# A change to a kernel

A Trainium2 kernel in raw Bass. Each change is traced through the code before it is run; then its result is given, and at the end why.

## The inputs

From the reference program:

~~~python
D_MODEL = 1024
BATCH = 1
SEQ = 256
DEPTH = 1
D_MIX = D_MODEL
D_CONV = D_MIX // 2
CONV_GROUPS = 8
D_GLA = D_MIX - D_CONV
GLA_HEADS = 4
HEAD_V = D_GLA // GLA_HEADS
HEAD_K = HEAD_V // 2
D_GLA_K = GLA_HEADS * HEAD_K
GATE_RANK = 16
GATE_NORMALIZER = 16.0
CHUNK = 64
D_FF = 2816
CONV_WIDTH = 3
EPS = 1e-6
SPLIT_SIZES = (D_CONV, D_CONV, D_CONV,
               D_GLA_K, D_GLA_K, D_GLA, D_GLA,
               GATE_RANK, GATE_RANK)
D_IN = sum(SPLIT_SIZES)
DEPTH_2 = 2
HEAD_DIM = 64
N_HEADS_TOTAL = D_MODEL // HEAD_DIM
N_HEADS_FOX = N_HEADS_TOTAL // 2
N_HEADS_SB = N_HEADS_TOTAL - N_HEADS_FOX
N_HEADS_SWA = N_HEADS_TOTAL
N_KV_SWA = max(1, N_HEADS_SWA // 8)
WINDOW = 128
Q_BLOCK = 128
ROPE_THETA = 500000.0
ROPE_DIM = HEAD_DIM // 4
D_FF_2 = ((8 * D_MODEL // 3 + 127) // 128) * 128
N_EXPERTS = 8
TOP_K = 2
D_FF_EXPERT = 7 * D_MODEL // 2
D_PLE = 256
LN_EPS = 1e-5
N_EVEN = (DEPTH_2 + 1) // 2
N_ODD = DEPTH_2 // 2
DEEPNORM_ALPHA = (2.0 * DEPTH_2) ** 0.25
def setup_inputs(seed=0):
    out = dict(first_inputs(seed))
    for name, value in second_inputs(seed + 1).items():
        if name != "x":
            out[name + "_2"] = value
    return out
def setup_inputs(seed=0):
    import zlib
    import numpy as np
    out = dict(_drawn_inputs(seed))
    spreads = {}
    factors = {'gate_bias_fwd': 3.655, 'gate_bias_bwd': 3.135, 'c_sinks_2': 7.821, 'router_b_2': 6.476}
    for name, (base, spread) in spreads.items():
        noise = np.random.default_rng([zlib.crc32(name.encode()), seed]).standard_normal(out[name].shape)
        drawn = base * np.exp(spread * noise) if base else spread * noise
        out[name] = jnp.asarray(drawn.astype(out[name].dtype))
    for name, factor in factors.items():
        out[name] = (out[name] * factor).astype(out[name].dtype)
    return out
~~~

## The kernel

This version passes the check below. Parts that the changes do not touch are left out, as marked.

~~~python
from contextlib import ExitStack
import concourse.bass as bass
from concourse import mybir
ALU = mybir.AluOpType
ACT = mybir.ActivationFunctionType
F32 = mybir.dt.float32
F32R = mybir.dt.float32r
I32 = mybir.dt.int32
U32 = mybir.dt.uint32
AX_X = mybir.AxisListType.X
P = 128
SEQ, D = 256, 1024
NT = SEQ // P
KD = D // P
# ... lines 15 to 18 left out
GLA_HEADS, HEAD_K, HEAD_V, GLA_CHUNK, RANK = 4, 64, 128, 64, 16
N_GK = GLA_HEADS * HEAD_K
C_GB, C_GC, C_GV, C_Q, C_K, C_V, C_GO, C_LR = 0, 512, 1024, 1536, 1792, 2048, 2560, 3072
D_IN = 3104
# ... lines 23 to 28 left out
FOX_W = N_AB * DH
AB_IN = 6 * FOX_W + N_AB
AB_QA, AB_KA, AB_VA, AB_FA = 0, FOX_W, 2 * FOX_W, 3 * FOX_W
# ... lines 32 to 36 left out
N_EXP, D_EXP, D_PLE = 8, 3584, 256
KE = D_EXP // P
ITEMS = N_EXP + 3
ALPHA = 4.0 ** 0.25
SB_SETS = 3
# ... lines 42 to 48 stand in the diff
        step = min(k, CHUNK // n) if n < NB else CHUNK // NB
        return (n0, n, [(k0, min(step, k - k0), m) for k0 in range(0, k, step)])
    def project(m, k, n):
        return [wide(m, k, n0, min(NB, n - n0)) for n0 in range(0, n, NB)]
    def gated(m):
        out = []
        for n0 in range(0, D_FF, NB):
            n = min(NB, D_FF - n0)
            out += [wide(m, KD, n0, n), wide(m, KD, D_FF + n0, n)]
        return out
    def ple(i):
# ... lines 60 to 66 stand in the diff
        ("ple0", ple(0)),
        ("qkv", project(w["qkv"], KD, SWA_IN)), ("c_out", project(w["c_out"], KD, D)),
        ("moe", []), ("ple1", ple(1)),
# ... lines 70 to 74 left out
def build(nc, a, out, upto="end"):
    weights = dict(
        w_in=a["w_in"][0], w_out=a["w_out"][0], w_up=a["w_up"][0], w_down=a["w_down"][0],
        ab_in=a["ab_w_in_2"][0], ab_out=a["ab_w_out_2"][0], ffn_up=a["ffn_w_gate_up_2"][0],
        ffn_down=a["ffn_w_down_2"][0], qkv=a["c_w_qkv_2"][0], c_out=a["c_w_out_2"][0],
# ... lines 80 to 83 left out
    stop = len(N_STREAM) if upto == "end" else N_STREAM.index(upto) + 1
    plan = weight_plan(weights)[:stop]
    live = set(N_STREAM[:stop])
    phase, chunk0 = {}, {}
    c = b = 0
    for name, blocks in plan:
        phase[name], chunk0[name] = [], c
        for n0, n, pieces in blocks:
            phase[name].append((b, c, n0, n, pieces))
# ... lines 93 to 95 left out
    LOOPS = {"w_in": (3, 2 * NB), "ab_in": (3, 2 * NB), "w_up": (5, NB), "ffn_up": (5, NB)}
    with ExitStack() as ctx:
# ... lines 98 to 118 left out
        def S(name):
            if name not in sems:
                sems[name] = ctx.enter_context(nc.semaphore(name))
            return sems[name]
# ... lines 123 to 143 left out
        route_i = sb("route_i", [P, 4], I32)
# ... lines 145 to 148 left out
        (p0, logd, tmp0, cum, e1, e2, e3, qk0, conv_w, gate_w, dec, ss8) = layout(
            at_phase, ("p0", [P, NT, D_IN], F32), ("logd", [P, NT, NB], F32), ("tmp0", [P, NT, NB], F32),
            ("cum", [P, 4, SEQ], F32), ("e1", [P, 4, SEQ], F32), ("e2", [P, 4, SEQ], F32),
            ("e3", [P, 4, SEQ], F32), ("qk0", [P, 4, SEQ], F32), ("conv_w", [P, 3, D_HALF], F32),
            ("gate_w", [2 * RANK + 1, 2 * N_GK], F32), ("dec", [P, 4, 4], F32), ("ss8", [P, 3, 8], F32))
        o_logd = at_phase + nbytes([P, NT, D_IN])
        (kout, st, lrt) = layout(
            o_logd, ("kout", [P, NT, NB], F32),
            ("st", [P, 2, 2, 2 * NT, P], F32),
            ("lrt", [2 * RANK + 1, SEQ], F32))
# ... lines 159 to 163 left out
        (p1, qk1, pt, stick, mask_fox, neg_head, ct, fbias, lf, cq, smx, mask_sb, keep_sb) = layout(
            at_phase, ("p1", [P, NT, AB_IN], F32), ("qk1", [P, 8, SEQ], F32), ("pt", [P, 2, SCW], F32),
            ("stick", [P, SB_SETS, 2, SCW], F32), ("mask_fox", [P, SCW], F32), ("neg_head", [P, N_AB, P], F32),
            ("ct", [P, SEQ], F32), ("fbias", [P, N_AB], F32), ("lf", [P, 3, NT, N_AB], F32),
            ("cq", [P, NT, N_AB], F32), ("smx", [P, 6, NT, N_AB], F32), ("mask_sb", [P, SCW], F32),
            ("keep_sb", [P, SCW], F32))
# ... lines 170 to 179 left out
        (xn_hi, xn_lo, xg_hi, xg_lo, mh_hi, mh_lo, mg, mh, rw) = layout(
            at_phase, ("xn_hi", [P, NT, D], F32R), ("xn_lo", [P, NT, D], F32R), ("xg_hi", [P, KD, P], F32R),
            ("xg_lo", [P, KD, P], F32R), ("mh_hi", [P, KE, P], F32R), ("mh_lo", [P, KE, P], F32R),
            ("mg", [P, NB], F32), ("mh", [P, 2, NB], F32), ("rw", [P, KD, N_EXP], F32))
# ... lines 184 to 186 left out
        psum = ctx.enter_context(nc.psum_tensor("psum", [P, 8, NB], F32))
        acc = [[psum[:, 2 * s + t, :] for t in range(NT)] for s in range(2)]
        scr = psum[:, 4:8, :]
# ... lines 190 to 206 left out
        def split_loop(eng, name, body, me=None, unroll=False):
            bl = phase[name]
            if name in LOOPS and not unroll:
                trips, _ = LOOPS[name]
                with eng.Fori(0, trips) as i:
# ... lines 212 to 224 left out
        def wait_used(eng, c, r=0):
            eng.wait_ge(S("w_used"), RING + c + RING * r)
        def wait_evacuated(eng, bb, r=0):
            eng.wait_ge(S(f"acc_free{bb % 2}"), bb // 2 + 2 + r)
        def last_block(name):
# ... lines 230 to 239 stand in the diff
                sp.dma_start(x[:, t, :], a["x"][0, t * P:(t + 1) * P, :]).then_inc(S(f"x_landed{t}"), 16)
            def load(k, r, src, nk, n):
# ... lines 242 to 244 left out
            def loads(name, r0=0):
                def body(blocks, r):
                    for _, cc, n0, n, ps in blocks:
                        for i, (k0, nk, m) in enumerate(ps):
# ... lines 249 to 255 stand in the diff
                    k = N_BEFORE_MOE
                    for j in range(MOE_PAIRS):
# ... lines 258 to 268 left out
                with sp.Fori(0, N_EXP) as i:
                    expert(i, i * R_ITEM)
                sp.wait_ge(S("routed"), 1)
                n_items = sp.value_load(route_i[0:1, 3:4], min_val=N_EXP, max_val=ITEMS)
                for j in range(ITEMS - N_EXP):
                    with sp.If(n_items > N_EXP + j):
                        e = sp.value_load(route_i[0:1, j:j + 1], min_val=0, max_val=N_EXP - 1)
                        expert(e, (N_EXP + j) * R_ITEM)
                    sp.end_ifs()
                if "ple1" in live:
                    loads("ple1", n_items * R_ITEM)
# ... lines 280 to 292 left out
        def _(pool):
# ... lines 294 to 312 left out
            pool.dma_start(rb_row[:], a["router_b_2"].broadcast_to([P, N_EXP])).then_inc(S("rb_landed"), 16)
            pool.memset(gate_w[:], 0.0)
# ... lines 315 to 320 left out
            for src, r, cc in (("gate_up_fwd", 0, 0), ("gate_up_bwd", RANK, N_GK)):
                pool.dma_start(gate_w[r:r + RANK, cc:cc + N_GK], a[src][0]).then_inc(S("gate_w_landed"), 16)
            for src, cc in (("gate_bias_fwd", 0), ("gate_bias_bwd", N_GK)):
                pool.dma_start(gate_w[2 * RANK:2 * RANK + 1, cc:cc + N_GK], a[src]).then_inc(S("gate_w_landed"), 16)
# ... lines 325 to 327 left out
            keep(tri_fwd[:], [[1, P]], 0, -1)
            keep(tri_bwd[:], [[-1, P]], 0, 1)
# ... lines 330 to 336 stand in the diff
            ya = y[:, :, 0:D_HALF]
            one(pool.tensor_tensor(gc, gc, gv, ALU.mult))
# ... lines 339 to 344 left out
            for dst, tap in ((ya, 2), (gv, 0), (gc, 1)):
                for t in range(NT):
                    pool.tensor_tensor(dst[:, t, :], dst[:, t, :], conv_w[:, tap, :], ALU.mult)
            one(None)
            one(pool.tensor_tensor(gv, gv, gc, ALU.add))
            one(pool.tensor_tensor(ya, ya, gv, ALU.add))
            pool.tensor_tensor(ya, ya, p0[:, :, C_GB:C_GB + D_HALF], ALU.mult).then_inc(S("ya_ready"), 1)
# ... lines 352 to 357 stand in the diff
                gain_row(3)
            if "ab_in" in live:
                for i in (4, 5):
                    gain_row(i)
                wait_phase_evacuated(pool, "w_down")
# ... lines 363 to 374 left out
            if "ffn_up" in live:
                for i in (6, 7):
                    gain_row(i)
            if "qkv" in live:
# ... lines 379 to 388 left out
                keep(mask_swa[:, P:SCW], [[1, SEQ]], -1, -1, NEG)
                pool.drain().then_inc(S("swa_mask_ready"), 1)
# ... lines 391 to 398 stand in the diff
            for s in range(2):
                act.sem_inc(S(f"acc_free{s}"), 1)
            def copy(o, i, func=ACT.Copy, **kw):
                return act.activation(o, i, func, **kw)
# ... lines 403 to 406 left out
            def round_to(c, r=0):
                while me.chunk < (c if me.looping else min(c, me.cap)):
                    round_chunk(me.chunk, r, CHUNK if me.looping else width[me.chunk])
                    me.chunk += 1
# ... lines 411 to 413 left out
            def operand(m):
                for j in range(4):
                    act.wait_ge(S("t_ready"), 4 * m + j + 1)
                    copy(xt_hi[:, 4 * (j % 2):4 * (j % 2) + 4, (j // 2) * P:(j // 2 + 1) * P],
                         scr[:, j, :].rearrange("p (k n) -> p k n", n=P)).then_inc(S("xt_hi_ready"), 1)
            def evacuate(name, dst):
                def body(blocks, r):
                    for bb, cc, n0, n, ps in blocks:
                        round_to(cc + len(ps) + 2, r)
                        wait_used(act, cc + len(ps), r)
                        for t in range(NT):
                            i = copy(dst[:, t, sl(ncol(name, n0, r), n)], acc[bb % 2][t][:, 0:n])
                        i.then_inc(S(f"acc_free{bb % 2}"), 1)
                split_loop(act, name, body, me)
            def log_sigmoid_tail(o, z):
                copy(o, z, ACT.Abs)
                act.drain()
                copy(o, o, ACT.Exp, scale=-1.0)
                act.drain()
                return copy(o, o, ACT.Ln, bias=1.0)
            def squares(name):
                for bb, cc, n0, n, ps in phase[name]:
                    round_to(cc + len(ps) + 2)
                    wait_used(act, cc + len(ps))
                    for t in range(NT):
                        col = 8 + NT * (n0 // NB) + t
                        copy(y[:, t, n0:n0 + n], acc[bb % 2][t][:, 0:n], ACT.Square, accum_out=stat[:, col:col + 1])
# ... lines 441 to 446 left out
            def pace(name):
                for bb, cc, n0, n, ps in phase[name]:
                    round_to(cc + len(ps) + 2)
# ... lines 450 to 464 stand in the diff
            act.wait_ge(S("cum_rest"), 1)
            copy(e3[:], e3[:], ACT.Exp).then_inc(S("gla_exp"), 1)
# ... lines 467 to 471 left out
            i.then_inc(S("q_half_ready"), 1)
            for t in range(NT):
# ... lines 474 to 480 stand in the diff
            copy(e2[:], psum[:, 0:4, 0:SEQ], ACT.Square).then_inc(S("o_sq"), 1)
            act.wait_ge(S("o_ms"), 1)
            copy(ss8[:, 1, :], ss8[:, 0, :], ACT.Sqrt).then_inc(S("o_root"), 1)
            operand(1)
            squares("w_out")
            root(1)
            def up_conv(blocks, r):
                (bg, cg, n0, n, _), (bv, cv, _, _, _) = blocks
                j, nc_ = n0 // NB, n // P
                end = cv + (cv - cg)
                def middle_tap(h, u, bb):
                    for k in range(nc_):
                        ch = h * KF + 4 * j + k
                        i = copy(u[:, k, :], acc_t(bb % 2, k), scale=cw[:, 1, ch:ch + 1])
                    i.then_inc(S("tap_mid"), 1)
                round_to(cv + 2)
# ... lines 497 to 505 left out
                round_to(end + 2)
# ... lines 507 to 528 left out
            if "ab_in" in live:
# ... lines 530 to 532 left out
                log_sigmoid_tail(lf[:, 1, :, :], lf[:, 0, :, :]).then_inc(S("lf_ln"), 1)
                for g in range(2):
                    for tile in range(4):
                        act.wait_ge(S("ab_t"), 4 * g + tile + 1)
                        copy(qk1[:, 2 * tile:2 * tile + 2, :], scr[:, tile, :].rearrange("p (f n) -> p f n", n=SEQ),
                             scale=DH ** -0.5 if tile < 2 else 1.0).then_inc(S("qk1_ready"), 1)
                softmax(0, s_all, smx)
                def sb_log(g):
                    act.wait_ge(S("sb_z"), g + 1)
                    log_sigmoid_tail(stick[:, g % SB_SETS], sb_banks(g)).then_inc(S("sb_ln"), 1)
# ... lines 543 to 569 left out
            def round_p(i):
                act.wait_ge(S("p_t"), i + 1)
                copy(ppt_hi[:], scr[:, 3, :].rearrange("p (k n) -> p k n", n=SEQ)).then_inc(S("ppt_hi_ready"), 1)
# ... lines 573 to 579 left out
            def ple(i, m, r=0):
                blocks = phase[f"ple{i}"]
                round_to(blocks[0][1] + RING, r)
                for bb, cc, n0, n, ps in blocks[0:2]:
                    wait_used(act, cc + len(ps), r)
                    for t in range(NT):
                        j = copy(p_out[:, t, n0:n0 + n], acc[bb % 2][t])
                    j.then_inc(S(f"acc_free{bb % 2}"), 1)
                operand(m)
                for q, (bb, cc, n0, n, ps) in enumerate(blocks[2:4]):
                    round_to(cc + len(ps) + 2, r)
                    wait_used(act, cc + len(ps), r)
                    for t in range(NT):
                        copy(sig[:, q, t, :], acc[bb % 2][t], ACT.Sigmoid).then_inc(S("sig_ready"), 1)
                    act.drain().then_inc(S(f"acc_free{bb % 2}"), 1)
# ... lines 595 to 615 left out
            def rounds(k0, k1, r):
                for k in range(k0, k1):
                    round_chunk(N_BEFORE_MOE + k, r, item_width(k))
            def take_item(n, k, r):
                act.wait_ge(S("gathered"), 3 * n + 1)
                copy(xg_hi[:], scr[:, 2:4, :].rearrange("p b (k n) -> p (b k) n", n=P)).then_inc(S("xg_hi_ready"), 1)
                rounds(k, k + 2, r)
                act.wait_ge(S("gathered"), 3 * n + 3)
                copy(selt[:], scr[:, 2, 0:SEQ])
                copy(gslot[:], scr[:, 2, SEQ:SEQ + 1]).then_inc(S("selt_ready"), 1)
            def item(i):
                c0, r = N_BEFORE_MOE, i * R_ITEM
                for j in range(MOE_PAIRS):
# ... lines 629 to 632 left out
                    rounds(4 * j + 4, 4 * j + 6, r)
# ... lines 634 to 637 left out
                    rounds(4 * j + 6, 4 * j + 8, r)
# ... lines 639 to 643 left out
                for n in range(2):
                    end = MOE_UP_CHUNKS + len(MOE_DOWN) * (n + 1)
                    rounds(k, end + 2, r)
# ... lines 647 to 649 left out
                        .then_inc(S("ys_hi_ready"), 1)
                take_item(i + 1, k, r)
            if "moe" in live:
# ... lines 653 to 663 stand in the diff
                        item(i)
                    act.end_ifs()
                me.cap = N_STATIC
                root(7)
            if "ple1" in live:
                me.chunk += RING
                ple(1, 10, n_items * R_ITEM)
        @block.vector
        def _(dve):
            me = Place()
            dve.sem_inc(S("lo_ready"), RING)
            TT, STT, TS = dve.tensor_tensor, dve.scalar_tensor_tensor, dve.tensor_scalar
            used_rows = [0]
            def split_chunk(k, r, n):
                dve.wait_ge(S("hi_ready"), k + 1 + RING * r)
                TT(w_lo[:, k % RING, 0:n], w_raw[:, k % RING, 0:n], w_hi[:, k % RING, 0:n].bitcast(F32), ALU.subtract)\
                    .then_inc(S("lo_ready"), 1)
            def round_to(c, r=0):
                while me.chunk < (c if me.looping else min(c, me.cap)):
                    split_chunk(me.chunk, r, CHUNK if me.looping else width[me.chunk])
                    me.chunk += 1
            def operand(m):
                for j in range(4):
                    dve.wait_ge(S("xt_hi_ready"), 4 * m + j + 1)
                    o = (slice(None), slice(4 * (j % 2), 4 * (j % 2) + 4), slice((j // 2) * P, (j // 2 + 1) * P))
                    TT(xt_lo[o], scr[:, j, :].rearrange("p (k n) -> p k n", n=P), xt_hi[o].bitcast(F32), ALU.subtract)\
# ... lines 690 to 709 left out
            def rms_after(n, i, name, done):
# ... lines 711 to 715 left out
                for t in range(NT):
                    for bb, _, n0, w_, _ in phase[name]:
                        k = STT(y[:, t, n0:n0 + w_], acc[bb % 2][t], stat[:, 4 + t:5 + t], g[:, n0:n0 + w_], ALU.mult, ALU.mult)
                        if t == NT - 1:
                            k.then_inc(S(f"acc_free{bb % 2}"), 1)
# ... lines 721 to 731 left out
            def follow_add(name):
                for bb, cc, n0, n, ps in phase[name]:
                    round_to(cc + len(ps) + 2)
                    wait_used(dve, cc + len(ps))
                    add_half(n0 // NB, lambda t: acc[bb % 2][t])
                    dve.sem_inc(S(f"acc_free{bb % 2}"), 1)
            def layer_norm(n, i, src=x):
# ... lines 739 to 742 left out
                TS(stat[:, 0:2], stat[:, 9:12:2], LN_EPS, None, ALU.add)
                inverse_root(n)
                g, b_ = row(i), row(i + 1)
                for t in range(NT):
                    STT(x[:, t, :], src[:, t, :], stat[:, 8 + 2 * t:9 + 2 * t], g, ALU.subtract, ALU.mult)
                    dve.drain()
                    STT(x[:, t, :], x[:, t, :], stat[:, 4 + t:5 + t], b_, ALU.mult, ALU.add)
                    dve.drain().then_inc(S("t_source"), 1)
                dve.sem_inc(S("gain_used"), 2)
            def follow(name):
                def body(blocks, r):
                    for bb, cc, n0, n, ps in blocks:
# ... lines 755 to 768 stand in the diff
            dve.drain().then_inc(S("cum_ready"), 1)
            chunks = lambda t: t.rearrange("p f (c n) -> p f c n", n=GLA_CHUNK)
            for d, last in ((0, GLA_CHUNK - 1), (1, 0)):
                for f in (2 * d, 2 * d + 1):
                    v = chunks(cum[:])[:, f, :, :]
                    i = TT(chunks(e3[:])[:, f, :, :], v[:, :, last:last + 1].broadcast_to([P, 4, GLA_CHUNK]), v, ALU.subtract)
# ... lines 775 to 780 left out
            for n, (e, q) in enumerate(((e1, 0), (e2, 2), (e3, 2))):
                dve.wait_ge(S("gla_exp"), n + 1)
                for d in range(2):
                    i = TT(e[:, 2 * d:2 * d + 2, :], e[:, 2 * d:2 * d + 2, :], qk0[:, q:q + 2, :], ALU.mult)
# ... lines 785 to 808 left out
            TS(ss8[:, 0, :], ss8[:, 2, :], 1.0 / HEAD_V, RMS_EPS, ALU.mult, ALU.add).then_inc(S("o_ms"), 1)
# ... lines 810 to 831 left out
            rms_after(1, 1, "w_out", "x_tile")
            def up_conv(blocks, r):
                (bg, cg, n0, n, _), (bv, cv, _, _, _) = blocks
                j, nc_ = n0 // NB, n // P
                def outer_taps(h, u, bb):
# ... lines 837 to 843 left out
                    dve.sem_inc(S(f"acc_free{bb % 2}"), 1)
# ... lines 845 to 853 left out
            def split_h(q, j, nc_):
                dve.wait_ge(S("ht_hi_ready"), q + 1)
                o = (slice(None), slice(4 * j, 4 * j + nc_))
                TT(ht_lo[o], uv[:, 0:nc_, :], ht_hi[o].bitcast(F32), ALU.subtract).then_inc(S("ht_ready"), 1)
# ... lines 858 to 904 left out
            if "ab_in" in live:
                operand(3)
                follow("ab_in")
                wait_phase_evacuated(dve, "ab_in")
# ... lines 909 to 921 left out
                wide = lambda m: m[:].unsqueeze(1).broadcast_to([P, 2, SCW])
# ... lines 923 to 951 left out
            def up_gated(blocks, r):
# ... lines 953 to 958 left out
                TT(uv[:, 0:nc_, :], ug[:, 0:nc_, :], acc_tall(bv % 2, nc_), ALU.mult).then_inc(S(f"acc_free{bv % 2}"), 1)
# ... lines 960 to 987 left out
            if "qkv" in live:
# ... lines 989 to 991 left out
                wait_phase_evacuated(dve, "qkv")
# ... lines 993 to 1019 left out
            def splits(k0, k1, r):
                for k in range(k0, k1):
                    split_chunk(N_BEFORE_MOE + k, r, item_width(k))
            def select(n):
                for t in range(NT):
                    dve.tensor_copy(cur[:, t:t + 1], slotc[:, bass.ds(n + t * ITEMS, 1)])
                    dve.tensor_copy(cur[:, 2 + t:3 + t], combc[:, bass.ds(n + t * ITEMS, 1)])
                dve.drain()
                for t in range(NT):
                    TS(sel[:, t, :], slot_row[:], cur[:, t:t + 1], None, ALU.is_equal)
                dve.drain().then_inc(S("sel_ready"), 1)
            def take_item(n, k, r):
                dve.wait_ge(S("gathered"), 3 * n + 2)
                dve.tensor_copy(xg_lo[:], scr[:, 0:2, :].rearrange("p b (k n) -> p (b k) n", n=P)).then_inc(S("xg_ready"), 1)
                splits(k, k + 2, r)
            def item(i):
                c0, r = N_BEFORE_MOE, i * R_ITEM
                for j in range(MOE_PAIRS):
# ... lines 1038 to 1044 left out
                    TT(mh[:, j % 2, :], mg[:], psum[:, 2 * (j % 2) + 1, :], ALU.mult).then_inc(S("mh_ready"), 1)
# ... lines 1046 to 1063 left out
                take_item(i + 1, k, r)
                dve.drain()
            def lo_h(i, j):
                dve.wait_ge(S("mh_hi_ready"), MOE_PAIRS * i + j + 1)
                TT(mh_lo[:, 4 * j:4 * j + 4, :], psum[:, 6 + j % 2, :].rearrange("p (k n) -> p k n", n=P),
                   mh_hi[:, 4 * j:4 * j + 4, :].bitcast(F32), ALU.subtract).then_inc(S("mh_split"), 1)
            tok = lambda c, w=N_EXP: route[:, c:c + NT * w].rearrange("p (t e) -> p t e", e=w)
# ... lines 1071 to 1075 left out
            cnt, over, over_before, pick, tmp8, eid8, one8 = (row8(k) for k in range(7))
            eidf = route[:, 226:230]
            cur = route[:, 230:234]
            idxf = route[:, 234:250].rearrange("p (t e) -> p t e", e=8)
            if "moe" in live:
                operand(9)
                dve.wait_ge(S("xn_hi_ready"), 1)
                TT(xn_lo[:], x[:], xn_hi[:].bitcast(F32), ALU.subtract)
                TS(y[:], x[:], ALPHA, None, ALU.mult)
                dve.memset(slotc[:, NT * ITEMS:], 0.0)
                dve.sem_inc(S("y_added"), 2)
                dve.memset(one8, 1.0)
                dve.tensor_copy(eid8, slot_row[:, 0:N_EXP])
# ... lines 1089 to 1094 stand in the diff
                for t in range(NT):
                    dve.max(top8[:, t, :], logits[:, t, :])
                dve.drain()
                TT(gap.unsqueeze(2), top8[:, :, 1:2], top8[:, :, 0:1], ALU.subtract)
# ... lines 1099 to 1103 left out
                for k, hot in ((0, hot1), (1, hot2)):
                    TT(hot, eid8.unsqueeze(1).broadcast_to([P, NT, N_EXP]), idxf[:, :, k:k + 1].broadcast_to([P, NT, N_EXP]),
                       ALU.is_equal)
                dve.drain()
                TT(selm, hot1, hot2, ALU.add)
                dve.drain().then_inc(S("chosen"), 1)
                dve.wait_ge(S("top_exp"), 1)
                TS(g2, gap_e, 1.0, None, ALU.add)
# ... lines 1112 to 1114 left out
                TT(g2, g1, gap_e, ALU.mult)
                dve.drain()
                for hot, g in ((hot1, g1), (hot2, g2)):
                    TT(hot, hot, g.unsqueeze(2).broadcast_to([P, NT, N_EXP]), ALU.mult)
                dve.drain()
                TT(comb, hot1, hot2, ALU.add)
                dve.wait_ge(S("ranks"), 1)
                TS(rank1, scr[:, 1, 0:NT * N_EXP].rearrange("p (t e) -> p t e", e=N_EXP), 1.0, None, ALU.add)
                dve.tensor_copy(cnt, scr[:, 1, 16:24])
                dve.drain()
# ... lines 1125 to 1139 stand in the diff
                    TT(pick, pick, over, ALU.mult)
                    dve.drain()
                    TT(tmp8, pick, eid8, ALU.mult)
                    dve.drain()
                    dve.reduce_sum(eidf[:, k:k + 1], tmp8, AX_X)
                    for src, dst in ((rank1, sc), (comb, cc_)):
                        TT(hot1, src, pick.unsqueeze(1).broadcast_to([P, NT, N_EXP]), ALU.mult)
                        dve.drain()
                        dve.reduce_sum(dst[:, :, N_EXP + k], hot1, AX_X)
# ... lines 1149 to 1160 stand in the diff
                    dve.end_ifs()
                me.cap = N_STATIC
                for t in range(NT):
# ... lines 1164 to 1166 left out
            if "ple1" in live:
                r = n_items * R_ITEM
# ... lines 1169 to 1171 left out
        def _(pe):
            pe.sem_inc(S("w_used"), RING)
            mm = pe.matmul
            def products(bl, r, hi, lo, r4=None, used=None):
                bb, cc, n0, n, ps = bl
                ra = 0 if r4 is not None else r
                rc = r if r4 is None else r4
                pe.wait_ge(S(f"acc_free{bb % 2}"), bb // 2 + 1 + ra)
                kmax = ps[-1][0] + ps[-1][1] - 1
                for i, (k0, nk, _) in enumerate(ps):
                    slot = (cc + i) % RING
                    pe.wait_ge(S("lo_ready"), RING + cc + i + 1 + RING * rc)
# ... lines 1184 to 1195 left out
            def products_t(bl, r):
                bb, cc, n0, n, ps = bl
                pe.wait_ge(S(f"acc_free{bb % 2}"), bb // 2 + 1 + r)
                for i, (k0, nk, _) in enumerate(ps):
                    slot = (cc + i) % RING
                    pe.wait_ge(S("lo_ready"), RING + cc + i + 1 + RING * r)
                    for kk in range(nk):
                        k = k0 + kk
                        for c_ in range(n // P):
                            cols = slice(kk * n + c_ * P, kk * n + (c_ + 1) * P)
                            o = acc_t(bb % 2, c_)
                            mm(o, w_hi[:, slot, cols], xt_hi[:, k, :], start=(k == 0 and c_ % 2 == 0), stop=False,
                               skip_group_check=True)
                            mm(o, w_hi[:, slot, cols], xt_lo[:, k, :], start=False, stop=False, skip_group_check=True)
                            m = mm(o, w_lo[:, slot, cols], xt_hi[:, k, :], start=False, stop=(k == KD - 1),
                                   skip_group_check=True)
                    m.then_inc(S("w_used"), 1)
            xh = lambda k, t: xt_hi[:, k, t * P:(t + 1) * P]
            xl = lambda k, t: xt_lo[:, k, t * P:(t + 1) * P]
            hh = lambda k, t: ht_hi[:, k, t * P:(t + 1) * P]
            hl = lambda k, t: ht_lo[:, k, t * P:(t + 1) * P]
            def turn(o, i):
                return pe.transpose(o, i, ident[:])
            def operand(m, src):
                if m == 0:
                    pe.wait_ge(S("ident_ready"), 1)
                for t in range(NT):
                    pe.wait_ge(S("t_source"), NT * m + t + 1)
                    for g in range(2):
                        for k in range(4):
                            i = turn(scr[:, 2 * t + g, k * P:(k + 1) * P], src[:, t, (4 * g + k) * P:(4 * g + k + 1) * P])
                        i.then_inc(S("t_ready"), 1)
                pe.wait_ge(S("xt_ready"), 4 * (m + 1))
# ... lines 1229 to 1251 stand in the diff
                for t in range(NT):
                    o = (g % 2) * SEQ + t * P
# ... lines 1254 to 1259 stand in the diff
                for h in range(GLA_HEADS):
                    lane = slice(HEAD_K * (h % 2), HEAD_K * (h % 2 + 1))
# ... lines 1262 to 1267 left out
            for t in range(NT):
                for g in range(4):
                    i = turn(scr[:, 3 * t, g * P:(g + 1) * P], e3[:, g, t * P:(t + 1) * P])
                i.then_inc(S("kout_t"), 1)
            pe.wait_ge(S("kout_ready"), 2)
            for g in range(4):
                for c_ in ((0, 1, 2) if g < 2 else (3, 2, 1)):
                    lane = slice(GLA_CHUNK * (c_ % 2), GLA_CHUNK * (c_ % 2 + 1))
                    for hp in range(2):
                        h = 2 * (g % 2) + hp
                        i = mm(kv_place(g, c_)[HEAD_K * hp:HEAD_K * (hp + 1), :],
                               kout[lane, c_ // 2, g * P + hp * HEAD_K:g * P + (hp + 1) * HEAD_K],
                               p0[lane, c_ // 2, C_V + h * HEAD_V:C_V + (h + 1) * HEAD_V], start=True, stop=True)
# ... lines 1281 to 1303 left out
            if "w_up" in live:
                pe.wait_ge(S("cw_landed"), 16)
                wait_phase_evacuated(pe, "w_out")
# ... lines 1307 to 1312 left out
            if "w_down" in live:
                project("w_down", hh, hl, lambda k0: pe.wait_ge(S("ht_ready"), k0 // 4 + 1))
            def scores(q, queries, keys):
                for h in range(8):
                    if q or h >= 4:
                        pe.wait_ge(S("at_s"), 8 * q + h - 3 if h >= 4 else 8 * q)
                    b_ = scr[:, h % 4, :]
# ... lines 1320 to 1324 left out
            def attend(q, probs, values, pt_):
# ... lines 1326 to 1333 left out
                for h in range(8):
# ... lines 1335 to 1337 left out
                    for k in range(3):
                        i = turn(psum[:, h % 2, k * P:(k + 1) * P], probs[:, h, k * P:(k + 1) * P])
                    i.then_inc(S("at_t"), 1)
                    if h:
# ... lines 1342 to 1350 stand in the diff
                mm(psum[:, 0, N_AB:2 * N_AB], ones[:], l0, start=True, stop=False)
                mm(psum[:, 0, N_AB:2 * N_AB], tri_incl[:], l1, start=False, stop=True)
# ... lines 1353 to 1371 stand in the diff
                turn_qk(1, AB_QS, AB_KS)
                def breaks(g):
# ... lines 1374 to 1390 left out
                def weigh(g):
                    pe.wait_ge(S("sb_a"), g + 1)
                    for u in range(2):
                        h = 2 * g + u
                        o = slice(h * DH, (h + 1) * DH)
                        v = lambda t: p1[:, t, AB_VS + h * DH:AB_VS + (h + 1) * DH]
# ... lines 1397 to 1429 left out
            if "ffn_down" in live:
                project("ffn_down", hh, hl, lambda k0: pe.wait_ge(S("ht_ready"), KP + k0 // 4 + 1))
# ... lines 1432 to 1530 left out
            if "moe" in live:
                operand(9, x)
                pe.wait_ge(S("rw_landed"), 16)
                for t in range(NT):
                    for k in range(KD):
                        for q, part in enumerate((xt_hi, xt_lo)):
                            m = mm(scr[:, 0, t * N_EXP:(t + 1) * N_EXP], part[:, k, t * P:(t + 1) * P].bitcast(F32), rw[:, k, :],
                                   start=(k == 0 and q == 0), stop=(k == KD - 1 and q == 1))
# ... lines 1539 to 1541 left out
                sm = lambda t: route[:, 80 + 8 * t:88 + 8 * t]
                mm(scr[:, 1, 0:8], tri_excl[:], sm(0), start=True, stop=True)
                mm(scr[:, 1, 8:16], ones[:], sm(0), start=True, stop=False)
# ... lines 1545 to 1557 stand in the diff
                    pe.end_ifs()
            if "ple1" in live:
                pe.wait_ge(S("y_added"), 2 * n_items + 2)
                ple(1, 10, n_items * R_ITEM)
_INS = ["x", "norm_mix_pre", "norm_mix_post", "norm_ffn_pre", "norm_ffn_post", "w_in", "conv_a", "gate_up_fwd",
        "gate_bias_fwd", "gate_up_bwd", "gate_bias_bwd", "gla_head_norm", "w_out", "w_up", "conv_ffn", "w_down",
        "p_2", "ln_mix_g_2", "ln_mix_b_2", "ln_ffn_g_2", "ln_ffn_b_2", "ab_w_in_2", "ab_b_f_2", "ab_w_out_2",
        "c_w_qkv_2", "c_sinks_2", "c_w_out_2", "ffn_w_gate_up_2", "ffn_w_down_2", "router_w_2", "router_b_2",
        "moe_w_gate_up_2", "moe_w_down_2", "ple_w_gate_2", "ple_w_proj_2"]
UPTO = "end"
def kernel(**inputs):
# ... lines 1569 to 1581 left out
    out = nc.dram_tensor("out", (1, SEQ, D), F32, kind="ExternalOutput").ap()
# ... lines 1583 to 1585 left out
~~~

## The check

Each version is built for the chip and then run in the instruction-level simulator with its race detector on. The run must end, and the outputs must be finite and agree with the reference within bounds. A version can fail by a data race, a semaphore race, a deadlock, NaN or inf, wrong values, a read of memory that it has not written, or a refusal by the build. The simulator fills memory that was never written with NaN and refuses most reads of bytes that still belong to an earlier tile. The race detector takes semaphore waits and drains, with what follows from them, as order. Queue order serves between TensorE's matmuls and transposes, except in the row-tile case below; on another engine it does not order a compute instruction's write after an earlier compute instruction's read, whatever the distance. It also counts as data races, when nothing orders them, two engines on one PSUM bank and 32-partition quadrant, reads included; two matmuls from different row tiles of one tiling mode into one bank and quadrant; and two Pool instructions in which different Q7 cores both read or both write the same 16 partitions, the cores being counted from each operand's start partition. A wait on an engine's compute instruction covers its earlier compute instructions. Most reads of SBUF or PSUM bytes last written under another tensor's name are refused, padding included.

## Change 1, to the kernel above

~~~diff
--- before.py
+++ after.py
@@ -42,7 +42,7 @@
 SCW = 3 * P
 NEG = -1.0e30
 DECAY = 1.0 / 16.0
-N_STREAM = ["w_in", "w_out", "w_up", "w_down", "ab_in", "ab_out", "ffn_up", "ffn_down", "ple0", "qkv", "c_out",
+N_STREAM = ["w_lr", "w_in", "w_out", "w_up", "w_down", "ab_in", "ab_out", "ffn_up", "ffn_down", "ple0", "qkv", "c_out",
             "moe", "ple1"]
 def weight_plan(w):
     def wide(m, k, n0, n):
@@ -60,7 +60,8 @@
         return [wide(w["ple_proj"][i], D_PLE // P, n0, NB) for n0 in range(0, D, NB)] + \
             [wide(w["ple_gate"][i], KD, n0, NB) for n0 in range(0, D, NB)]
     return [
-        ("w_in", project(w["w_in"], KD, D_IN)), ("w_out", project(w["w_out"], KD, D)),
+        ("w_lr", [wide(w["w_in"], KD, C_LR, 2 * RANK)]),
+        ("w_in", project(w["w_in"], KD, C_LR)), ("w_out", project(w["w_out"], KD, D)),
         ("w_up", gated(w["w_up"])), ("w_down", project(w["w_down"], KF, D)),
         ("ab_in", project(w["ab_in"], KD, AB_IN)), ("ab_out", project(w["ab_out"], KD, D)),
         ("ffn_up", gated(w["ffn_up"])), ("ffn_down", project(w["ffn_down"], KF, D)),
@@ -230,10 +231,8 @@
             return phase[name][-1][0]
         def wait_phase_evacuated(eng, name):
             wait_evacuated(eng, last_block(name))
-            wait_evacuated(eng, last_block(name) - 1)
-        def end_chunk(name):
-            _, cc, _, _, ps = phase[name][-1]
-            return cc + len(ps)
+            if len(phase[name]) > 1:
+                wait_evacuated(eng, last_block(name) - 1)
         @block.sync
         def _(sp):
             for t in range(NT):
@@ -249,7 +248,7 @@
                             load(cc + i, r + r0, m[k0 * P:(k0 + nk) * P, sl(ncol(name, n0, r), n)]
                                  .rearrange("(k p) n -> p k n", p=P), nk, n)
                 split_loop(sp, name, body)
-            for name in N_STREAM[:min(stop, 11)]:
+            for name in N_STREAM[:min(stop, N_STREAM.index("moe"))]:
                 loads(name)
             if "moe" in live:
                 def expert(e, r):
@@ -330,7 +329,7 @@
             keep(tri_fwd[:, GLA_CHUNK:P], [[0, P - GLA_CHUNK]], -GLA_CHUNK, 1)
             keep(tri_bwd[:, 0:GLA_CHUNK], [[0, GLA_CHUNK]], GLA_CHUNK - 1, -1)
             pool.drain().then_inc(S("tri_ready"), 1)
-            for bb in (0, 1, 2):
+            for bb in (1, 2, 3):
                 wait_evacuated(pool, bb)
             pool.wait_ge(S("conv_w_landed"), 16)
             gc, gv = p0[:, :, C_GC:C_GC + D_HALF], p0[:, :, C_GV:C_GV + D_HALF]
@@ -352,6 +351,7 @@
             if "w_up" in live:
                 pool.wait_ge(S("t_source"), 2 * NT)
                 pool.dma_start(cw_rows[:], a["conv_ffn"][0].rearrange("j (k p) -> k j p", p=P)).then_inc(S("cw_landed"), 16)
+                pool.dma_start(rw[:], a["router_w_2"][0].rearrange("(k p) e -> p k e", p=P)).then_inc(S("rw_landed"), 16)
                 pool.dma_start(pn[:], a["p_2"][0, 0].rearrange("(t p) n -> p t n", p=P)).then_inc(S("p_landed"), 16)
             gain_row(2)
             if "w_up" in live:
@@ -391,8 +391,6 @@
             if "moe" in live:
                 for i in (10, 11):
                     gain_row(i)
-                wait_phase_evacuated(pool, "c_out")
-                pool.dma_start(rw[:], a["router_w_2"][0].rearrange("(k p) e -> p k e", p=P)).then_inc(S("rw_landed"), 16)
         @block.scalar
         def _(act):
             me = Place()
@@ -450,15 +448,16 @@
             squares_x(lambda t: act.wait_ge(S(f"x_landed{t}"), 16))
             root(0)
             operand(0)
-            round_to(2)
+            evacuate("w_lr", p0)
+            act.wait_ge(S("lr_t"), 1)
+            copy(lrt[0:2 * RANK, :], scr[0:2 * RANK, 0, 0:SEQ])\
+                .then_inc(S("lrt_ready"), 1)
+            act.wait_ge(S("gate_pre"), 1)
+            log_sigmoid_tail(tmp0[:], scr[:, 2:4, :]).then_inc(S("gate_ln"), 1)
             evacuate("w_in", p0)
-            act.wait_ge(S("lr_t"), 1)
-            copy(lrt[0:2 * RANK, :], scr[0:2 * RANK, 0, 0:SEQ]).then_inc(S("lrt_ready"), 1)
             act.wait_ge(S("qk_t"), 1)
             copy(qk0[:, 0:2, :], scr[:, 1, :].rearrange("p (f n) -> p f n", n=SEQ), scale=HEAD_K ** -0.5)
             copy(qk0[:, 2:4, :], scr[:, 2, :].rearrange("p (f n) -> p f n", n=SEQ)).then_inc(S("qk0_ready"), 1)
-            act.wait_ge(S("gate_pre"), 1)
-            log_sigmoid_tail(tmp0[:], psum[:, 0:2, :]).then_inc(S("gate_ln"), 1)
             act.wait_ge(S("cum_ready"), 1)
             copy(e1[:], cum[:], ACT.Exp).then_inc(S("gla_exp"), 1)
             copy(e2[:], cum[:], ACT.Exp, scale=-1.0).then_inc(S("gla_exp"), 1)
@@ -474,7 +473,6 @@
                 act.wait_ge(S("kout_t"), t + 1)
                 copy(kout[:, t, :], scr[:, 3 * t, :]).then_inc(S("kout_ready"), 1)
             go = p0[:, :, C_GO:C_GO + D_HALF]
-            wait_evacuated(act, 5)
             copy(go, go, ACT.Silu).then_inc(S("go_ready"), 1)
             act.wait_ge(S("gla_o"), NT)
             act.wait_ge(S("e2_free"), 1)
@@ -653,11 +651,11 @@
                 operand(9)
                 copy(xn_hi[:], x[:]).then_inc(S("xn_hi_ready"), 1)
                 round_p(1)
+                rounds(0, 2, 0)
                 act.wait_ge(S("top_gap"), 1)
                 copy(route[:, 142:144], route[:, 140:142], ACT.Exp).then_inc(S("top_exp"), 1)
-                act.wait_ge(S("routed"), 1)
+                act.wait_ge(S("counted"), 1)
                 n_items = act.value_load(route_i[0:1, 3:4], min_val=N_EXP, max_val=ITEMS)
-                rounds(0, 2, 0)
                 take_item(0, 2, 0)
                 with act.Fori(0, ITEMS) as i:
                     with act.If(i < n_items):
@@ -755,14 +753,14 @@
                         round_to(cc + len(ps) + 2, r)
                 split_loop(dve, name, body, me)
             rms_before(0, 0)
+            dve.memset(lrt[2 * RANK:2 * RANK + 1, :], 1.0).then_inc(S("lrt_ones"), 1)
             operand(0)
-            round_to(2)
+            follow("w_lr")
+            dve.wait_ge(S("gate_ln"), 1)
+            STT(logd[:], scr[:, 2:4, :], 0.0, tmp0[:], ALU.min, ALU.subtract).then_inc(S("logd_ready"), 1)
             follow("w_in")
             wait_phase_evacuated(dve, "w_in")
             dve.memset(q_half[:], 0.0).then_inc(S("q_half_zero"), 1)
-            dve.memset(lrt[2 * RANK:2 * RANK + 1, :], 1.0).then_inc(S("lrt_ones"), 1)
-            dve.wait_ge(S("gate_ln"), 1)
-            STT(logd[:], psum[:, 0:2, :], 0.0, tmp0[:], ALU.min, ALU.subtract).then_inc(S("logd_ready"), 1)
             dve.wait_ge(S("cum_t"), 1)
             cum_ps = psum[:, 2:4, :].rearrange("p b (f n) -> p (b f) n", n=SEQ)
             dve.tensor_copy(cum[:], cum_ps)
@@ -1089,6 +1087,7 @@
                 dve.wait_ge(S("logits"), 1)
                 dve.wait_ge(S("rb_landed"), 16)
                 split_p(1)
+                splits(0, 2, 0)
                 TT(logits, scr[:, 0, 0:NT * N_EXP].rearrange("p (t e) -> p t e", e=N_EXP),
                    rb_row[:].unsqueeze(1).broadcast_to([P, NT, N_EXP]), ALU.add)
                 dve.drain()
@@ -1125,15 +1124,17 @@
                 TT(rank1, rank1, selm, ALU.mult)
                 TS(over, cnt, float(P), None, ALU.is_gt)
                 dve.drain()
-                dve.tensor_tensor_scan(over_before, one8, over, 0.0, ALU.mult, ALU.add)
                 sc, cc_ = (v.rearrange("p (t i) -> p t i", i=ITEMS) for v in (slotc[:, 0:NT * ITEMS], combc[:, 0:NT * ITEMS]))
                 TS(sc[:, :, 0:N_EXP], rank1, -1.0, None, ALU.add)
                 dve.tensor_copy(cc_[:, :, 0:N_EXP], comb)
-                dve.drain()
+                dve.tensor_tensor_scan(over_before, one8, over, 0.0, ALU.mult, ALU.add)
+                dve.reduce_sum(eidf[:, 3:4], over, AX_X)
+                dve.drain()
+                select(0)
+                TS(route_i[:, 3:4], eidf[:, 3:4], float(N_EXP), None, ALU.add).then_inc(S("counted"), 1)
                 TT(over_before, over_before, over, ALU.subtract)
-                dve.reduce_sum(eidf[:, 3:4], over, AX_X)
-                dve.drain()
-                TS(eidf[:, 3:4], eidf[:, 3:4], float(N_EXP), None, ALU.add)
+                take_item(0, 2, 0)
+                dve.drain()
                 for k in range(ITEMS - N_EXP):
                     TS(pick, over_before, float(k), None, ALU.is_equal)
                     dve.drain()
@@ -1149,12 +1150,9 @@
                         dve.drain()
                     TS(sc[:, :, N_EXP + k], sc[:, :, N_EXP + k], -1.0 - P, None, ALU.add)
                     dve.drain()
-                dve.tensor_copy(route_i[:], eidf)
+                dve.tensor_copy(route_i[:, 0:3], eidf[:, 0:3])
                 dve.drain().then_inc(S("routed"), 1)
                 n_items = dve.value_load(route_i[0:1, 3:4], min_val=N_EXP, max_val=ITEMS)
-                select(0)
-                splits(0, 2, 0)
-                take_item(0, 2, 0)
                 with dve.Fori(0, ITEMS) as i:
                     with dve.If(i < n_items):
                         item(i)
@@ -1229,23 +1227,19 @@
             def project(name, hi, lo, used=None):
                 split_loop(pe, name, lambda blocks, r: [products(b_, r, hi, lo, used=used) for b_ in blocks])
             operand(0, y)
-            project("w_in", xh, xl)
-            wait_evacuated(pe, 6)
-            wait_evacuated(pe, 5)
+            project("w_lr", xh, xl)
+            wait_phase_evacuated(pe, "w_lr")
             for t in range(NT):
                 i = turn(scr[0:2 * RANK, 0, t * P:(t + 1) * P], p0[:, t, C_LR:C_LR + 2 * RANK])
             i.then_inc(S("lr_t"), 1)
-            for f in range(4):
-                for t in range(NT):
-                    i = turn(scr[:, 1 + f // 2, (f % 2) * SEQ + t * P:(f % 2) * SEQ + (t + 1) * P],
-                             p0[:, t, C_Q + f * P:C_Q + (f + 1) * P])
-            i.then_inc(S("qk_t"), 1)
             pe.wait_ge(S("lrt_ready"), 1)
             pe.wait_ge(S("lrt_ones"), 1)
             pe.wait_ge(S("gate_w_landed"), 64)
             for t in range(NT):
-                i = mm(psum[:, t, :], lrt[:, t * P:(t + 1) * P], gate_w[:], start=True, stop=True)
+                i = mm(scr[:, 2 + t, :], lrt[:, t * P:(t + 1) * P], gate_w[:], start=True, stop=True)
             i.then_inc(S("gate_pre"), 1)
+            project("w_in", xh, xl)
+            wait_phase_evacuated(pe, "w_in")
             pe.wait_ge(S("logd_ready"), 1)
             pe.wait_ge(S("tri_ready"), 1)
             for g in range(4):
@@ -1254,6 +1248,11 @@
                     i = mm(psum[:, 2 + g // 2, o:o + P], logd[:, t, g * P:(g + 1) * P], (tri_fwd if g < 2 else tri_bwd)[:],
                            start=True, stop=True)
             i.then_inc(S("cum_t"), 1)
+            for f in range(4):
+                for t in range(NT):
+                    i = turn(scr[:, 1 + f // 2, (f % 2) * SEQ + t * P:(f % 2) * SEQ + (t + 1) * P],
+                             p0[:, t, C_Q + f * P:C_Q + (f + 1) * P])
+            i.then_inc(S("qk_t"), 1)
             pe.wait_ge(S("q_in"), 1)
             pe.wait_ge(S("k_in"), 1)
             for d in range(2):
@@ -1342,9 +1341,18 @@
                         pv(h - 1)
                 pv(7).then_inc(S("at_o"), 1)
             if "ab_in" in live:
+                def turn_qk(g, cq_, ck_):
+                    for tile in range(4):
+                        for f in range(2):
+                            for t in range(NT):
+                                c_ = (cq_ if tile < 2 else ck_) + (2 * (tile % 2) + f) * P
+                                i = turn(scr[:, tile, f * SEQ + t * P:f * SEQ + (t + 1) * P], p1[:, t, c_:c_ + P])
+                        i.then_inc(S("ab_t"), 1)
+                    pe.wait_ge(S("qk1_ready"), 4 * (g + 1))
                 operand(3, x)
                 project("ab_in", xh, xl)
                 wait_phase_evacuated(pe, "ab_in")
+                turn_qk(0, AB_QA, AB_KA)
                 pe.wait_ge(S("lf_ready"), 1)
                 l0, l1 = lf[:, 2, 0, :], lf[:, 2, 1, :]
                 mm(psum[:, 0, 0:N_AB], tri_incl[:], l0, start=True, stop=True)
@@ -1353,19 +1361,10 @@
                 mm(psum[0:N_AB, 1, 0:P], l0, tri_incl[:], start=True, stop=True)
                 mm(psum[0:N_AB, 1, P:SEQ], l0, ones[:], start=True, stop=False)
                 mm(psum[0:N_AB, 1, P:SEQ], l1, tri_incl[:], start=False, stop=True).then_inc(S("lf_cum"), 1)
-                def turn_qk(g, cq_, ck_):
-                    for tile in range(4):
-                        for f in range(2):
-                            for t in range(NT):
-                                c_ = (cq_ if tile < 2 else ck_) + (2 * (tile % 2) + f) * P
-                                i = turn(scr[:, tile, f * SEQ + t * P:f * SEQ + (t + 1) * P], p1[:, t, c_:c_ + P])
-                        i.then_inc(S("ab_t"), 1)
-                    pe.wait_ge(S("qk1_ready"), 4 * (g + 1))
                 def qh(h):
                     return qk1[DH * (h % 2):DH * (h % 2 + 1), h // 2, :]
                 def kh(h):
                     return qk1[DH * (h % 2):DH * (h % 2 + 1), 4 + h // 2, :]
-                turn_qk(0, AB_QA, AB_KA)
                 pe.wait_ge(S("fox_cum_ready"), 1)
                 scores(0, qh, kh)
                 pe.wait_ge(S("at_s"), 8)
@@ -1545,13 +1544,13 @@
                 mm(scr[:, 1, 8:16], tri_excl[:], sm(1), start=False, stop=True)
                 mm(scr[:, 1, 16:24], ones[:], sm(0), start=True, stop=False)
                 mm(scr[:, 1, 16:24], ones[:], sm(1), start=False, stop=True).then_inc(S("ranks"), 1)
-                pe.wait_ge(S("routed"), 1)
-                n_items = pe.value_load(route_i[0:1, 3:4], min_val=N_EXP, max_val=ITEMS)
                 pe.wait_ge(S("sel_ready"), 1)
                 pe.wait_ge(S("ppt_ready"), 2)
                 gather(xn_hi, 6)
                 gather(xn_lo, 4)
                 turn_sel(0)
+                pe.wait_ge(S("counted"), 1)
+                n_items = pe.value_load(route_i[0:1, 3:4], min_val=N_EXP, max_val=ITEMS)
                 with pe.Fori(0, ITEMS) as i:
                     with pe.If(i < n_items):
                         item(i)
~~~

### Trace

1. Hunks in order.
 - `N_STREAM`, `weight_plan`: new first phase `w_lr` (columns 3072..3103); `w_in` now covers 0..3071.
 - Helpers: `wait_phase_evacuated` skips the second wait for a one-block phase; `end_chunk` is removed.
 - Sync: load list cut at `N_STREAM.index("moe")`.
 - Pool: waits on blocks 1, 2, 3; `rw` DMA moved to the `w_up` section, losing its `c_out` wait.
 - Act: `w_lr` evacuated, `lrt` copied and gate log done before `w_in`; gate PSUM moves to `scr[:, 2:4]`; `wait_evacuated(act, 5)` removed; `rounds(0, 2, 0)` earlier; new semaphore `counted`.
 - DVE: `lrt` ones and `logd` earlier; `select(0)`, `splits`, `take_item(0, 2, 0)` earlier; `route_i` written in two parts.
 - PE: gate before `w_in`, cum before q/k turns, `turn_qk(0, ...)` before the lf sums, gathers before the count.

2. Block numbers. `w_lr` is block 0; its 32 columns by 8 k-tiles are the size of the old last block. `w_in` has six blocks, 1..6. Total blocks stay 7, and the same pieces exist, so later phases keep their numbers. `acc_free0`: initial 1, plus blocks 0, 2, 4, 6 gives 5; `acc_free1`: 1 plus 1, 3, 5 gives 4. `wait_phase_evacuated("w_in")` asks block 6: 6//2+2 = 5, and block 5: 4. Both are met exactly at the end. `w_lr` asks `acc_free0` >= 2, met by block 0. The one-block guard also avoids a block −1.

3. Does the loop still fit? `LOOPS["w_in"]` has 3 trips of 1024 columns, so blocks 1 and 2 stand for trips 0..2. PE's wait for block 1 in trip r is `acc_free1` >= 1+r, for block 2 `acc_free0` >= 2+r; the first trip needs 1 and 2, the last 3 and 4. Evacuation supplies those. The tail is now empty; the tail code is left out, while the printed bodies of `evacuate` and `loads` iterate over a list and tolerate none.

4. Lookahead: the old `round_to(2)` entered the loop two chunks ahead of chunk 0. `evacuate("w_lr", p0)` calls `round_to(0 + 1 + 2)`, so the index is 3, two ahead of `w_in`'s chunk 1. `follow("w_lr")` does the same on DVE. Chunk 0 is rounded at its own `width`, not at `CHUNK`, since `me.looping` is off. The last trip's lookahead reaches chunks of `w_out`, whose blocks are full width.

5. Could the early gate deadlock? PE: products of chunk 0, `lr_t`, waits `lrt_ready` (act, after evacuation and `lr_t`), `lrt_ones` (DVE, before its `operand(0)`), `gate_w_landed` (Pool DMAs). It then fires `gate_pre`; act fires `gate_ln`; DVE fires `logd_ready`; all then go to `w_in`. No engine needs a `w_in` product before its part, so there is no cycle.

6. PSUM banks. Gate output is banks 6, 7; `w_in` products use 0..3 while act and DVE read 6, 7. Act reads first, DVE only after `gate_ln`. The former bank contents, the operand transposes, were consumed before PE passed `xt_ready`. Later turns into `scr[:, 1 + f // 2, ...]` touch banks 5, 6; PE has by then waited `logd_ready`, which follows DVE's read and, through `gate_ln`, act's. Bank 4's `lrt` copy is covered by `lrt_ready`. Cum in banks 2, 3 follows `wait_phase_evacuated(pe, "w_in")`.

7. Does `lrt` share bytes? By the layout, o_logd = 24832; `kout` ends at 28928, `st` at 37120, so `lrt` is 37120..38144. `e1` starts at 24832+4096+4096+4096 = 37120. Act writes `e1` only after waiting `gate_pre`, so PE's read of `lrt` is over, and `lrt_ones` precedes it. Nothing else printed uses those bytes in between.

8. Removed `wait_evacuated(act, 5)`: `Silu` reads `go`, written by act itself. Act's earlier wait on `qk_t` follows PE's wait for blocks 5 and 6, so the write is ordered through PE. Pool's 1, 2, 3 ask `acc_free1` >= 2, `acc_free0` >= 3, `acc_free1` >= 3: gb, gc, gv.

9. `rw` lands much earlier. Its offset is 8192·2 + 4096·2 + 14336·2 + 2048 + 4096 = 59392, ending 59648. `conv_w` spans 53504..59648, so `rw` covers its last 256 bytes. Pool multiplies by `conv_w` before `one(None)` and the later adds, and the DMA comes after the wait for `t_source` 2·NT; the body of `one` is left out, but that source contains `ya`. In the printed attention layout, with 8 heads of 64, the sum is 24640+8192+3072+9216+1536+4096+1024+32+192+64+384+1536+1536 = 55520, below 59392. `gate_w` starts at 59648. The layouts of lines 159–163 and 170–179 are left out, so whether they reach byte 59392 cannot be checked.

10. `turn_qk(0, ...)` earlier: it waits `qk1_ready` >= 4. Act first does the lf logarithm, fed by DVE from evacuated `p1`, and signals `lf_ln` before the `ab_t` waits. No printed step there needs PE's lf sums. `scr` is free after `operand(3)`, and lf sums use banks 0, 1.

11. MoE start. Act rounds chunks 0, 1 before waiting `top_gap`; DVE splits them before producing it. DVE waits on act's rounds only, act on loads, which do not wait for `routed`. No cycle.

12. `select(0)` reads columns 0 of `slotc` and `combc`, written by the TS and copy before the drain. `cur` is columns 230..233 and `eidf` 226..229, disjoint. The count TS reads `eidf[:, 3:4]` after that drain, and `counted` is attached to the TS itself. The later `route_i[:, 0:3]` copy leaves column 3 alone; sync still waits `routed`. Converting to int32 on the write is what the previous copy did as well; the output is SBUF.

13. Is there a cycle around `take_item`? DVE fires `sel_ready` and `counted`, then waits `gathered` 2. PE gathers after `sel_ready`; act takes `gathered` 1 after `counted`. DVE's `splits(2, 4, 0)` waits on act's rounds of those chunks, which come after `gathered` 1. Every edge points back to something already issued. PE's overwrite of bank 5 follows the drains after DVE's reads of rank and count.

14. Is `over_before` safe? The scan is drained before the in-place subtract, and `dve.drain()` follows `take_item` before the `pick` loop reads it. The loop writes only columns N_EXP+k and SBUF scratch, so PE working on item 0 meets none of it.

15. Weighing: every printed suspicion closes. The riskiest access is the early `rw` DMA into bytes of `conv_w`, closed by `pool.wait_ge(S("t_source"), 2 * NT)` and Pool's own completed steps; the hidden layouts and the empty loop tail remain as residual risk. The forecast is that the version will pass.

Verdict before the run: it passes the check (chance of passing: 84 in 100).

### Result

The version passed the check.

## Why change 1 passed

A near version failed with a data race:

~~~text
RaceCondition: Single-core race (core 0)
READ(route_68) without proper synchronization with prior op WRITE(route_68) which is DVE instruction #542, but this READ is only synchronized with DVE instructions through #541.
Prior Instruction I-4145 : DVE TensorTensor out=[dt.float32@route_68_set+186:[[256, 128], [1, 8]]] in=[dt.float32@route_68_set+186:[[256, 128], [1, 8]], dt.float32@route_68_set+178:[[256, 128], [1, 8]]] op=AluOpType.subtract 
[cut]
~~~

From that version to this one:

~~~diff
--- before.py
+++ after.py
@@ -1135,4 +1135,5 @@
                 TT(over_before, over_before, over, ALU.subtract)
                 take_item(0, 2, 0)
+                dve.drain()
                 for k in range(ITEMS - N_EXP):
                     TS(pick, over_before, float(k), None, ALU.is_equal)
~~~

The easiest place to break was the in-place `TT(over_before, over_before, over, ALU.subtract)`. The loop's first `TS(pick, over_before, float(k), None, ALU.is_equal)` reads its result on the same engine. The `dve.drain()` after `take_item(0, 2, 0)` orders the two.

The near version lacks only that drain. Its message names the subtract I-4145 as DVE instruction #542, writing `route_68`; the reader is not printed and is likely that first `TS`.

DVE does wait inside `take_item`, but those waits reach back only to work that others learned of. Act passes `act.wait_ge(S("counted"), 1)` before it rounds the chunks that DVE splits there. `counted` rides on the `TS` into `route_i[:, 3:4]`, the line just before the subtract and likely #541. The subtract comes after that increment, so no wait covers it.

The deciding rule is the checker's: only waits and drains order a same-engine read after a write. The Trainium skill's Vector engine page also says such a read is not safe by itself, yet it measured that one intervening DVE op removes the stale read. Ops do intervene here, so harm on a chip is not shown (not run). Before the change, a drain between the subtract and the loop protected the read.

The trace in hindsight. The forecast was right. Step 14 decided it: it put the scan's drain before the subtract and found that "`dve.drain()` follows `take_item` before the `pick` loop reads it". The near version's message confirms that this drain is needed.

Recounting gives the same block waits (5 and 4), layout bytes (37120, 53504, 59392, 59648) and attention sum 55520.

Step 15 ranked the early `rw` load as riskiest, whereas the near version broke at step 14's line. Steps 3 and 9 left the loop tail and hidden layouts open; the pass settles both for the simulator. Step 9 also leaned on the unprinted body of `one` and a head count taken from the reference, and step 4's single chunk on the unprinted `CHUNK`.

To carry over. When a Vector instruction is moved behind a semaphore increment and a helper with its own waits is put between it and its reader, check what those waits trace back to. They cover work before the increment, so a later write still needs a drain or a wait that covers it.
